# A change to a kernel

A Trainium2 kernel in raw Bass. Each change is traced through the code before it is run; then its result is given, and at the end why.

## The inputs

From the reference program:

~~~python
D_MODEL = 1024
BATCH = 1
SEQ = 256
DEPTH = 1
HEAD_DIM = 64
A_Q_HEADS = 8
A_KV_HEADS = 2
A_WINDOW = 128
B_GROUPS = ((128, 1), (512, 4), (2048, 16))
B_HEADS_PER_GROUP = 8
A_WIDTH = A_Q_HEADS * HEAD_DIM
B_WIDTH = B_HEADS_PER_GROUP * HEAD_DIM
N_BRANCHES = 2
N_BUCKETS = 32
MAX_DISTANCE = 1024
REL_HEADS = A_Q_HEADS + len(B_GROUPS) * B_HEADS_PER_GROUP
PROJ_SIZES = (A_WIDTH, A_KV_HEADS * HEAD_DIM, A_KV_HEADS * HEAD_DIM,
              len(B_GROUPS) * B_WIDTH, len(B_GROUPS) * B_WIDTH, len(B_GROUPS) * B_WIDTH,
              A_WIDTH, B_WIDTH, N_BRANCHES * D_MODEL)
IN_WIDTH = sum(PROJ_SIZES)
EPS = 1e-6
NEG_INF = -1e30
DEPTH_2 = 2
BRANCH_W = D_MODEL // 2
N_BRANCH = 3
NSA_HEADS = 8
NSA_GROUPS = 2
NSA_HPG = NSA_HEADS // NSA_GROUPS
NSA_DH = BRANCH_W // NSA_HEADS
NSA_KV = NSA_GROUPS * NSA_DH
CMP_BLOCK = 32
CMP_STRIDE = 16
CMP_HIDDEN = 2 * NSA_DH
SEL_BLOCK = 64
SEL_TOPK = 8
WINDOW = 512
Q_BLOCK = 128
RET_HEADS = 4
RET_DK = RET_DV // 2
def setup_inputs(seed=0):
    out = dict(first_inputs(seed))
    for name, value in second_inputs(seed + 1).items():
        if name != "x":
            out[name + "_2"] = value
    return out
def setup_inputs(seed=0):
    import zlib
    import numpy as np
    out = dict(_drawn_inputs(seed))
    spreads = {}
    factors = {'norm_gain': 8.0,
     'q_norm_a': 8.0,
     'k_norm_a': 8.0,
     'q_norm_b': 8.0,
     'k_norm_b': 8.0,
     'sink_a': 8.0,
     'b_merge': 8.0,
     'cmp_pe_k_2': 29.328,
     'ret_gn_2': 23.12,
     'conv_b_2': 162.706,
     'conv_ln_b_2': 51.696,
     'rel_table_2': 8.0,
     'norm_mix_2': 8.0,
     'cmp_w1_k_2': 8.0,
     'cmp_w2_k_2': 8.0,
     'cmp_pe_v_2': 8.0,
     'cmp_w1_v_2': 8.0,
     'cmp_w2_v_2': 8.0,
     'conv_w_2': 5.464,
     'conv_ln_g_2': 50.353,
     'norm_mlp_2': 8.0}
    for name, (base, spread) in spreads.items():
        noise = np.random.default_rng([zlib.crc32(name.encode()), seed]).standard_normal(out[name].shape)
        drawn = base * np.exp(spread * noise) if base else spread * noise
        out[name] = jnp.asarray(drawn.astype(out[name].dtype))
    for name, factor in factors.items():
        out[name] = (out[name] * factor).astype(out[name].dtype)
    return out
~~~

## The kernel

This version passes the check below. Parts that the changes do not touch are left out, as marked.

~~~python
from contextlib import ExitStack
import numpy as np
import concourse.bass as bass
from concourse import mybir
F32 = mybir.dt.float32
F32R = mybir.dt.float32r
ALU = mybir.AluOpType
ACT = mybir.ActivationFunctionType
AX = mybir.AxisListType
P = 128
TOKENS, D = 256, 1024
NB = TOKENS // P
KC = D // P
HD = 64
H = 8
HALF = 4 * 512
PAIRS = [0, 4, 1, 5, 2, 6, 3, 7]
SLOTS = 6
HI_SLOTS = 3
# ... lines 20 to 27 left out
TOEP = 3 * P
RUN = 2 * P
A_ROW, B_ROW = 2 * 3 * RUN, 2 * 5 * RUN
ROW = A_ROW + B_ROW + 512
# ... lines 32 to 41 left out
NORMED = ["qa", "kava", "qb0", "qb1", "qb2", "kb0", "kb1", "kb2"]
# ... lines 43 to 45 left out
FIRST_WIDE = ["ga", "gb", "mg0", "mg1", "mg2", "mg3"]
# ... lines 47 to 59 left out
FIRST_HALVES = halves_of(FIRST_PANELS, ())
# ... lines 61 to 63 left out
def transposed(name):
    return [f"{name}{b}" for b in range(NB)]
def by_columns(name):
    return [f"{name}{b}{i}" for i in range(2) for b in range(NB)]
def units_first():
    return [("A", h, 1) for h in PAIRS] + [("B", h, 2) for h in range(H)]
# ... lines 70 to 85 left out
def make_plan(panels, steps, slots, extra):
    steps = list(steps)
    plan = {}
    for p in panels:
        for s in range(KC):
            at = []
# ... lines 92 to 95 left out
            plan[p, s] = at + [(e, 0) for e in extra.get((p, s), [])]
    assert not steps
    return plan
FIRST_PLAN = make_plan(FIRST_WIDE, pair_steps(units_first(), 0), range(KC), {("mg2", 3): ["yA"]})
# ... lines 100 to 107 left out
def plan_tiles(plan, units):
    out = []
    for steps in plan.values():
        for e, u, *g in steps:
            if e == "S":
                out += [score_tile(units[2 * u + i], g[0]) for i in range(2)]
            elif e == "T":
                out += [f"T{units[u][0]}{units[u][1]}{g}" for g in range(units[u][2])]
            elif e in ("R0", "R2"):
                out += [e, f"R{int(e[1]) + 1}"]
            elif e in ("rot", "oR", "cv", "cz", "y", "yA"):
                out += transposed(e)
# ... lines 120 to 128 stand in the diff
def last_half(name, p, halves):
    i = [h for h, _ in halves].index(name)
    return p.startswith("cmpH") or all(q != p for _, q in halves[i + 1:])
def used_before(name, halves):
    i = [h for h, _ in halves].index(name)
# ... lines 134 to 136 left out
class Turns:
    def __init__(self, names, buffers, before=None):
        self.before = before or [0] * buffers
        self.at, count = {}, list(self.before)
        start = sum(self.before)
        for i, n in enumerate(names):
            b = (start + i) % buffers
            self.at[n] = (b, count[b])
            count[b] += 1
        self.after = count
        self.each = [c - b for c, b in zip(count, self.before)]
class Part:
    def __init__(self, tiles, panels, halves, high, names, l):
        self.turns = dict(tile=tiles, panel=panels, half=halves, high=high)
        self.halves = names
        self.l = l
    def turn(self, kind, name):
        t = self.turns[kind]
        b, before = t.at[name]
        return b, before if self.l is None else self.l * t.each[b] + before
# ... lines 157 to 166 left out
def area_map(sizes):
    at, end = {}, 0
    for name, size in sizes:
        at[name] = (end, end + size)
        end += size
    return at, end
AREA_1, END_1 = area_map([
# ... lines 174 to 178 left out
BUCKETS = 32
# ... lines 180 to 184 left out
def within(name, skip, size):
    at = AREA_2[name][0] + skip
# ... lines 187 to 198 left out
LOW_OF_BRANCH = (AREA_2["yc"], AREA_2["brT_lo"], within("L", 0, 1024))
# ... lines 200 to 204 left out
AREA = max(END_1, END_2)
def block_kernel(nc, a, out):
    ctx = ExitStack()
    with ctx:
        def sb(name, *shape):
            return ctx.enter_context(nc.sbuf_tensor(name, [P, *shape], F32))
        def sem(name):
            return ctx.enter_context(nc.semaphore(name))
# ... lines 213 to 216 left out
        ring, ring_lo = both_types("ring", SLOTS + HI_SLOTS, HALF)
        hT_hi = ctx.enter_context(nc.sbuf_tensor("hT_high", [P, KC, TOKENS], F32R))
        hT_lo = ctx.enter_context(nc.sbuf_tensor("hT_low", [P, KC, TOKENS], F32R))
# ... lines 220 to 229 left out
        area, area_r = both_types("area", AREA)
# ... lines 231 to 237 left out
        def head_bias(kind, head, odd):
            at, n = (0, 3) if kind == "A" else (A_ROW, 5)
# ... lines 240 to 245 left out
        def one(name):
            if name == "sga":
                return decay[:, :, :].rearrange("p h t -> p (h t)")
            s, e = AREA_1[name]
            return area[:, s:e]
# ... lines 251 to 253 left out
        def parts(name, at, n):
            s = name[0] + at
            return area_r[:, s:s + n]
# ... lines 257 to 278 left out
        low = stat[:, 223:224]
        rstd_sq = st(232, 2)
        rstd_half = st(234, 2)
        ident_loaded = sem("identity_loaded")
# ... lines 283 to 291 stand in the diff
        par_loaded = sem("layer_parameters_loaded")
        bmerge_loaded = sem("merge_bias_loaded")
        gain_loaded = sem("norm_gain_loaded")
        x_high = sem("operand_high_part_ready")
        En_loaded = sem("layer_bias_loaded")
        E_loaded = [sem(f"head_bias{i}_loaded") for i in range(2)]
        E_used = sem("head_bias_used")
        half_loaded = [sem(f"half{i}_loaded") for i in range(SLOTS)]
        half_used = sem("half_used")
        high_ready = sem("high_part_ready")
# ... lines 302 to 360 left out
        part_1 = Part(TILES_1, PANELS_1, HALVES_1, HIGH_1, FIRST_HALVES, None)
# ... lines 362 to 380 left out
        def width_of(name):
            return 4 * 280 if name.startswith("vsg") else 4 * 256 if name.startswith("kava") else HALF
        def places(part, n):
            if n < len(part.halves):
                name = part.halves[n][0]
                slot, before = part.turn("half", name)
                return name, slot, before, part.turns["high"].at[name][0]
            name = LAYER_HALVES[n - len(part.halves)][0]
            slot, before = HALVES_2.at[name]
            if part.l is not None:
                before = part.l * HALVES_2.each[slot] + (HALVES_2.each[slot] + before)
            return name, slot, before, HIGH_2.at[name][0]
        def past_end(part, n):
            return part.l == LAYERS - 1 and n >= len(part.halves)
        def round_half(act, part, n):
            if past_end(part, n):
                return
            name, slot, before, hi = places(part, n)
            if n >= HI_SLOTS:
# ... lines 400 to 408 stand in the diff
        def round_after(act, part, *used):
            for half in used:
                round_half(act, part, index_of(part, half) + HI_SLOTS)
        def low_half(g, part, n):
            if past_end(part, n):
                return
# ... lines 415 to 420 stand in the diff
                g.tensor_tensor(ring_lo[:, slot, w // 2:w], ring[:, slot, w // 2:w], ring_lo[:, SLOTS + hi, w // 2:w], ALU.subtract)\
                 .then_inc(low_ready, 1)
                return
            g.wait_ge(high_ready, count(part, len(FIRST_HALVES), N_HALVES, n + 1))
            g.tensor_tensor(ring_lo[:, slot, 0:w], ring[:, slot, 0:w], ring_lo[:, SLOTS + hi, 0:w], ALU.subtract).then_inc(low_ready, 1)
        def next_ready(part, i, b):
            return (0 if part.l is None else 4 * (part.l + 1)) + 2 * i + b + 1
        def sorted_columns(t, i, b):
            return t[:, 4 * i:4 * i + 4, :].rearrange("p k (i b s) -> p k b i s", b=NB, s=2)[:, :, b]
        def first_branch_parts(t):
            if t == 0:
                return (parts(AREA_1["qaT"], 0, 1024).rearrange("p (c t) -> p c t", c=4),
                        decay_r[:, :, :])
            return [parts(AREA_1["qbT"], 1024 * i, 1024).rearrange("p (c t) -> p c t", c=4) for i in range(2)]
        def branch_parts(i):
            return [parts(at, skip, 1024).rearrange("p (c t) -> p c t", c=4)
                    for at, skip in ((AREA_2["brT"], 1024 * i), (LOW_OF_BRANCH[i], 0))]
        def hidden_parts():
            return [parts(AREA_2["ffT"], 8192 * i, 8192).rearrange("p (k t) -> p k t", k=32) for i in range(2)]
# ... lines 440 to 443 left out
        def tile_sem(part, name):
            return tile_evicted[part.turn("tile", name)[0]]
        def panel_sem(part, name):
            return panel_evicted[part.turn("panel", name)[0]]
# ... lines 448 to 458 left out
        def normed_out(v, part, i):
# ... lines 460 to 487 left out
            v.sem_inc(y_ready, 1)
# ... lines 489 to 515 left out
                for b in range(NB):
                    to = heads_of_group(y[:, b, :], i)
                    e = v.tensor_tensor(to, to, heads_of_group(yc[:, b, :], i), ALU.add)
                e.then_inc(y_ready, 1)
# ... lines 520 to 531 stand in the diff
                if i >= SLOTS:
                    wait_used(sp, part, part.halves[i - SLOTS][0])
                w = width_of(name)
                sp.dma_start(ring[:, slot, 0:w], source[:, 0:w]).then_inc(half_loaded[slot], 16)
            def load_first(i):
                name = FIRST_HALVES[i][0]
                load_half(part_1, name, a["w_first"][i])
# ... lines 539 to 548 stand in the diff
                load_first(i)
            sp.wait_ge(rows_stored, 16 * 3)
            Es = one("E").rearrange("p (s j) -> p s j", s=2)
            def load_bias(n):
                if n >= 2:
                    sp.wait_ge(E_used, n - 1)
                if n < 4:
                    for i in range(2):
                        for odd in range(2):
                            sp.dma_start(Es[odd:P:2, n % 2, i * TOEP:(i + 1) * TOEP], head_bias("A", n + 4 * i, odd))\
                              .then_inc(E_loaded[n % 2], 16)
                else:
                    for odd in range(2):
                        sp.dma_start(Es[odd:P:2, n % 2, 0:5 * P], head_bias("B", n - 4, odd)).then_inc(E_loaded[n % 2], 16)
            names = [h for h, _ in FIRST_HALVES]
# ... lines 564 to 567 left out
            sp.wait_ge(squares, NB)
            wait_done(sp, tile_done, part_1, "tile", "x11")
            sp.dma_start(x[:, :, :], a["x"].rearrange("(b p) d -> p b d", p=P)).then_inc(x_again, 16)
            used_at = {}
            for slot, steps in enumerate(FIRST_PLAN.values()):
# ... lines 573 to 585 left out
            sp.wait_ge(group_done, 4)
            sp.dma_start(two("En").rearrange("p (h j) -> p h j", h=H), toeplitz()).then_inc(En_loaded, 16)
            sp.dma_start(two("gain"), a["gains"][0].partition_broadcast(P)).then_inc(gain_loaded, 16)
            wait_done(sp, panel_done, part_1, "panel", "br01")
            sp.dma_start(decay[:, :, :], a["decay"]).then_inc(decay_loaded, 16)
            for i in range(SLOTS):
                name = LAYER_HALVES[i][0]
                slot = HALVES_2.at[name][0]
                wait_used(sp, part_1, FIRST_HALVES[len(FIRST_HALVES) - SLOTS + i][0])
                sp.dma_start(ring[:, slot, :], a["w_layers"][i]).then_inc(half_loaded[slot], 16)
            for l in range(LAYERS):
                part = layer(l)
                for i, (name, p) in enumerate(LAYER_HALVES):
                    if i >= SLOTS:
                        load_half(part, name, a["w_layers"][l * N_HALVES + i])
                    if name == "down0/6":
                        sp.wait_ge(squared, l * 8 + 8)
                        sp.dma_start(two("gain"), a["gains"][l + 1].partition_broadcast(P)).then_inc(gain_loaded, 16)
# ... lines 604 to 606 left out
                sp.wait_ge(panel_done[b], before + 1)
                sp.dma_start(par[:, :], a["par"][l + 1]).then_inc(par_loaded, 16)
                for i in range(SLOTS):
                    name = LAYER_HALVES[i][0]
                    slot = HALVES_2.at[name][0]
                    wait_used(sp, part, LAYER_HALVES[len(LAYER_HALVES) - SLOTS + i][0])
                    sp.dma_start(ring[:, slot, :], a["w_layers"][l * N_HALVES + (N_HALVES + i)]).then_inc(half_loaded[slot], 16)
            for b in range(NB):
                sp.wait_ge(result_ready, b + 1)
                sp.dma_start(out.rearrange("(b p) d -> b p d", p=P)[b], tok[:, b, :]).then_inc(stored, 16)
            sp.wait_ge(stored, 32)
            sp.wait_ge(par_loaded, 16 * LAYERS)
            for s in range(SLOTS):
                sp.wait_ge(half_loaded[s], 16 * (HALVES_2.after[s] + (LAYERS - 1) * HALVES_2.each[s]))
        @block.tensor
        def _(pe):
# ... lines 623 to 650 left out
            def rows_out(part, name, of, halves, width=512, plan=None, step=None, ready=None, after={}):
                ps, done = panel_for(part, name)
                for i, half in enumerate(halves):
                    if ready:
                        ready(i)
                    hi, lo = (w[:, 0:4 * width].rearrange("p (k n) -> p k n", k=4) for w in wait_parts(part, half))
# ... lines 657 to 672 left out
            def columns_out(part, name):
                ps, done = panel_for(part, name)
                for i in range(2):
                    hi, lo = (w.rearrange("p (k n) -> p k n", k=KC) for w in wait_parts(part, f"{name}/{i}"))
# ... lines 677 to 683 left out
            def columns_out_by_chunks(part, name, before_last, after):
                ps, done = panel_for(part, name)
                for group in range(2):
                    if group:
                        before_last()
                    for i in range(2):
                        hi, lo = (w.rearrange("p (k n) -> p k n", k=KC) for w in wait_parts(part, f"{name}/{i}"))
# ... lines 691 to 700 left out
            def turn(part, name, source, n=4, rows=P):
                ps, done = tile_for(part, name)
                for i in range(n):
                    mm = pe.transpose(ps[0:rows, i * P:(i + 1) * P], source(i), ident[:, :])
                mm.then_inc(done, 1)
            def turn_columns(part, name, rows, i, ready, base):
                pe.wait_ge(ready, base + (i + 1))
                for b in range(NB):
                    turn(part, f"{name}{b}{i}", lambda c: rows[:, b, (4 * i + c) * P:(4 * i + c + 1) * P])
# ... lines 710 to 712 left out
            def project_merged(part, branch, of, last_chunk, base):
                rows_out(part, branch, of, [f"{branch}/0"], after={2: lambda: turn_columns(part, "m", tok, 0, merged, base)})
# ... lines 715 to 717 left out
            def turn_next(part, i, b):
                pe.wait_ge(h_ready, next_ready(part, i, b))
                turn(part, f"n{b}{i}", lambda c: tok[:, b, (4 * i + c) * P:(4 * i + c + 1) * P])
            def turn_next_at(part, i, at):
                return {at + b: lambda b=b: turn_next(part, i, b) for b in range(NB)}
# ... lines 723 to 728 left out
            part = part_1
            onehot = parts(AREA_1["onehot"], 0, ROW)[0:2 * BUCKETS + 1, :].rearrange("p (t j) -> p t j", t=9)
            tabs = parts(AREA_1["tabs_parts"], 0, 40)[0:2 * BUCKETS + 1, :]
            def keep_clock(n):
# ... lines 733 to 743 stand in the diff
                def product(k, of, w, first=False, last=False):
                    for b in range(NB):
                        mm = pe.matmul(ps[:, b, :], of[:, k, b * P:(b + 1) * P], w[:, k % 4, :], start=first, stop=last)
                    return mm
                for i in range(2):
                    ks = range(4 * i, 4 * i + 4)
                    low, high = (ring_lo[:, s, :].rearrange("p (k n) -> p k n", k=4)
                                 for s in (part.turn("half", f"qa/{i}")[0], SLOTS + part.turn("high", f"qa/{i}")[0]))
                    pe.wait_ge(x_high, 2 * i + NB)
                    if i == 0:
                        pe.wait_ge(first_high, 1)
                    else:
                        pe.wait_ge(high_ready, 2)
                    for k in ks:
# ... lines 758 to 765 stand in the diff
                    if i == 0:
                        pe.wait_ge(first_low, 1)
                    else:
                        pe.wait_ge(low_ready, 2)
                    for k in ks:
                        if k == 2:
                            pe.wait_ge(low_ready, 1)
# ... lines 773 to 782 stand in the diff
                pe.matmul(ps[0:H, :], tabs[:, t * H:(t + 1) * H], onehot[:, i, :], start=True, stop=True).then_inc(done, 1)
            staged = tok[:, :, :].rearrange("p b (s n) -> p b s n", s=2)
            def turn_heads(n):
                p = NORMED[n]
                for b in range(NB):
                    pe.wait_ge(head_normed, NB * n + b + 1)
                    turn(part, f"{p}{b}", lambda c: staged[:, b, n % 2, c * P:(c + 1) * P], n=1 if p == "kava" else 4)
            for n, p in enumerate(FIRST_PANELS[:11]):
                between = {k: lambda i=i: head_bias_row(i) for (q, k), i in BIAS_AT.items() if q == p}
                if p == "qb0":
                    between[5] = lambda: turn_heads(0)
                if p == "qa":
                    first_panel()
                else:
                    rows_out(part, p, of_h, two_halves(p), 256 if p == "kava" else 512, after=between)
                if 2 <= n <= len(NORMED):
                    turn_heads(n - 1)
            qaT, kaT = one("qaT").rearrange("p (c t) -> p c t", c=4), one("kaT")
            qbT = one("qbT").rearrange("p (g c t) -> p g c t", g=3, c=4)
            kbT = one("kbT").rearrange("p (g c t) -> p g c t", g=3, c=4)
            va = one("va").rearrange("p (b n) -> p b n", b=2)
            vb = one("vb").rearrange("p (g b n) -> p g b n", g=3, b=2)
# ... lines 805 to 830 left out
            def open_group(u, base):
                if u % GROUP == 0 and (base is not None or u):
                    pe.wait_ge(group_evicted, u // GROUP if base is None else base + u // GROUP)
# ... lines 834 to 886 left out
            for l in range(LAYERS):
# ... lines 888 to 909 left out
                def compress(i):
                    name, half = (("cmpHk", "w1k"), ("cmpHv", "w1v"))[i]
# ... lines 912 to 971 left out
                def step_layer(e, u, g=0):
                    kind, h, _ = units[u]
# ... lines 974 to 1059 left out
                def turn_last(b):
                    pe.wait_ge(z_ready, l * NB + b + 1)
                    turn(part, f"z{b}1", lambda c: x[:, b, (4 + c) * P:(5 + c) * P])
# ... lines 1063 to 1072 left out
        def _(act):
            def row_squares(b, n):
                return act.activation(tok[:, b, :], x[:, b, :], ACT.Square, accum_out=ss[:, b:b + 1]).then_inc(squares, 1)
            def evict_next(part, i, b):
                ps = tile_of(act, part, f"n{b}{i}")
                act.activation(hT_hi[:, 4 * i:4 * i + 4, b * P:(b + 1) * P], ps[:, :].rearrange("p (c t) -> p c t", c=4),
                               ACT.Copy).then_inc(x_high, 1)
            def finish_next(part):
                for b in range(NB):
                    act.wait_ge(h_ready, next_ready(part, 1, b))
                    if b:
                        act.wait_ge(squares, 2 + 4 * (0 if part.l is None else part.l + 1) + b)
                    act.activation(two("sq")[:, 0:D], x[:, b, :], ACT.Square, accum_out=ss[:, b:b + 1]).then_inc(squares, 1)
# ... lines 1086 to 1095 stand in the diff
            def evict_x(i, b):
                ps = tile_of(act, part, f"x{b}{i}")
                for c in range(4):
# ... lines 1099 to 1116 stand in the diff
            rows_b = rows[:, A_ROW:A_ROW + B_ROW].rearrange("p (s g j) -> p g s j", s=2, g=5)
            def evict_bias_row(t):
                ps = tile_of(act, part, f"bias{t}")
                if t == 8:
                    to, of = rows[:, A_ROW + B_ROW:ROW], ps[0:H, :]
                else:
                    to = rows_a[:, t] if t < 3 else rows_b[:, t - 3]
                    of = ps[0:H, :].rearrange("p (s j) -> p s j", s=2)
                act.activation(to, of, ACT.Copy).then_inc(tile_sem(part, f"bias{t}"), 1)
            def store_bias_rows():
                for last_tile, s, e in ((2, 0, A_ROW), (7, A_ROW, A_ROW + B_ROW), (8, A_ROW + B_ROW, ROW)):
                    for t in range(last_tile - 2, last_tile + 1):
                        b, before = part.turn("tile", f"bias{t}")
                        act.wait_ge(tile_evicted[b], before + 1)
                    act.dma_start(bias_rows[:, s:e], rows[:, s:e]).then_inc(rows_stored, 16)
            squares_of = one("L").rearrange("p (b n) -> p b n", b=4)
            gain = dict(qa=0, kava=1, qb0=2, qb1=2, qb2=2, kb0=3, kb1=3, kb2=3)
            def evict_heads(n):
                p = NORMED[n]
# ... lines 1136 to 1168 left out
            def step_first(e, u, g=0):
# ... lines 1170 to 1176 left out
                elif e == "T":
                    PT = one("PT").rearrange("p (s g j) -> p s g j", s=2, g=2)[:, u % 2]
                    if u >= 2:
                        wait_products(act, part, u - 2)
                    for g in range(n):
                        ps = tile_of(act, part, f"T{kind}{h}{g}")
                        act.activation(PT[:, g, :], ps[:, :], ACT.Copy).then_inc(tile_sem(part, f"T{kind}{h}{g}"), 1)
                elif e == "V" and u + 2 < len(units):
                    exp_first(u + 2)
            for n, p in enumerate(FIRST_PANELS[:17]):
                for s in range(KC):
                    if s == 4:
                        round_after(act, part, f"{p}/0")
                    elif s == 6 and p == "qb0":
                        evict_heads(0)
                    if (p, s) in BIAS_AT:
                        evict_bias_row(BIAS_AT[p, s])
                    for e in FIRST_PLAN.get((p, s), []):
                        step_first(*e)
# ... lines 1196 to 1203 stand in the diff
                        if n >= 1:
                            act.wait_ge(head_sum, NB * (n - 1) + b + 1)
                        act.activation(squares_of[:, b, 0:w], ps[:, b, 0:w], ACT.Square, scale=rstd[:, b:b + 1]).then_inc(head_sq, 1)
                elif p in ("vb0", "vb1", "vb2"):
                    g = int(p[2])
                    to = one("vb").rearrange("p (g b n) -> p g b n", g=3, b=2)
                    for b in range(NB):
                        act.activation(to[:, g, b, :], ps[:, b, :], ACT.Identity, scale=rstd[:, b:b + 1]).then_inc(panel_sem(part, p), 1)
                elif p in ("ga", "gb"):
                    to = one("mgt").rearrange("p (c b n) -> p c b n", c=4, b=2)[:, :, 1, :]
                    for b in range(NB):
                        act.activation(to[:, b + 2 * (p == "gb"), :], ps[:, b, :], ACT.Tanh, scale=rstd_half[:, b:b + 1]).then_inc(gate_tanh, 1)
                else:
                    c = int(p[2])
                    to = one("mgt").rearrange("p (c b n) -> p c b n", c=4, b=2)
                    src = tok[:, :, :].rearrange("p b (s n) -> p b s n", s=2)
                    if c == 0:
                        bg, before = part.turn("panel", "gb")
                        act.wait_ge(panel_evicted[bg], before * 2 + 2)
                    for b in range(NB):
# ... lines 1224 to 1230 stand in the diff
            def evict_merged(part, i):
                for b in range(NB):
                    ps = tile_of(act, part, f"m{b}{i}")
                    if part.l is None:
                        to, of = sorted_columns(hT_hi, i, b), ps[:, :].rearrange("p (c i s) -> p c i s", c=4, s=2)
                    else:
                        to, of = hT_hi[:, 4 * i:4 * i + 4, b * P:(b + 1) * P], ps[:, :].rearrange("p (c t) -> p c t", c=4)
                    act.activation(to, of, ACT.Copy, scale=0.5).then_inc(merged_high, 1)
            round_after(act, part, "br00/0", "br01/0", "br10/0")
            evict_merged(part, 0)
            round_after(act, part, "br11/0")
            evict_merged(part, 1)
            round_after(act, part, "wo0/0", "wo0/1", "wo1/0")
# ... lines 1244 to 1246 left out
            round_after(act, part, "wo1/1")
            for l in range(LAYERS):
                part = layer(l)
                tz = two("tz").rearrange("p (b n) -> p b n", b=2)
                round_after(act, part, "gr/0")
# ... lines 1252 to 1276 left out
                def step_layer(e, u, g=0):
                    kind, h, _ = units[u]
# ... lines 1279 to 1282 left out
                    elif e == "T":
# ... lines 1284 to 1287 left out
                        act.activation(PT, ps[:, 0:3 * P], ACT.Copy).then_inc(tile_sem(part, f"T{kind}{h}0"), 1)
# ... lines 1289 to 1319 left out
                    elif e == "PcT":
                        ps = tile_of(act, part, "PcT")
                        act.activation(two("PcT"), ps[:, :], ACT.Copy).then_inc(tile_sem(part, "PcT"), 1)
                    elif e == "y":
                        for b in range(NB):
                            ps = tile_of(act, part, f"y{b}")
                            act.activation(branch_parts(0)[0][:, :, b * P:(b + 1) * P], ps[:, :].rearrange("p (c t) -> p c t", c=4),
                                           ACT.Copy, scale=0.5).then_inc(y_high, 1)
# ... lines 1328 to 1376 left out
                for i in range(FF_PANELS):
                    round_after(act, part, f"ff{i}/0")
                    act.wait_ge(squares_full, l * 8 + (i + 1))
                    act.activation(hidden_parts()[0][:, 4 * i:4 * i + 4, :], sq[:, i % 2, :].rearrange("p (k t) -> p k t", k=4),
                                   ACT.Copy).then_inc(squares_high, 1)
# ... lines 1382 to 1394 left out
        def _(v):
            part = part_1
            v.memset(one("tabs")[2 * BUCKETS:2 * BUCKETS + 1, :], 1.0).then_inc(pad_ready, 1)
# ... lines 1398 to 1407 left out
            def bias_table_parts():
                whole, split = one("tabs"), parts(AREA_1["tabs_parts"], 0, 40)
                first_copy, second_copy, mask = slice(0, BUCKETS), slice(BUCKETS, 2 * BUCKETS), slice(2 * BUCKETS, 2 * BUCKETS + 1)
                v.wait_ge(table_loaded, 16 * 4)
                v.tensor_copy(split[first_copy, :], whole[first_copy, :]).then_inc(table_parts, 1)
                v.tensor_copy(split[mask, :], whole[mask, :]).then_inc(table_parts, 1)
                v.tensor_copy(split[second_copy, :], whole[second_copy, :])
                v.drain()
                v.tensor_tensor(split[second_copy, :], whole[second_copy, :], split[second_copy, :], ALU.subtract).then_inc(table_parts, 1)
            lows = [0]
            def lows_to(part, half):
                until = index_of(part, half) + HI_SLOTS + 1
                for n in range(lows[0], until):
                    low_half(v, part, n)
                lows[0] = until
# ... lines 1423 to 1433 left out
            def outputs_low(part, name, to, scale, base):
                for b in range(NB):
                    ps = tile_of(v, part, f"{name}{b}")
                    v.wait_ge(y_high, base + (b + 1))
                    bs = slice(b * P, (b + 1) * P)
                    v.scalar_tensor_tensor(to[1][:, :, bs], ps[:, :].rearrange("p (c t) -> p c t", c=4), scale,
                                           to[0][:, :, bs], ALU.mult, ALU.subtract).then_inc(tile_sem(part, f"{name}{b}"), 1)
            def low_tile(part, name, i, b, scale):
                ps = tile_of(v, part, f"{name}{b}{i}")
                ks, bs = slice(4 * i, 4 * i + 4), slice(b * P, (b + 1) * P)
                if part.l is None:
                    lo, of, hi = sorted_columns(hT_lo, i, b), ps[:, :].rearrange("p (c i s) -> p c i s", c=4, s=2), sorted_columns(hT_hi, i, b)
                else:
                    lo, of, hi = hT_lo[:, ks, bs], ps[:, :].rearrange("p (c t) -> p c t", c=4), hT_hi[:, ks, bs]
                v.scalar_tensor_tensor(lo, of, scale, hi, ALU.mult, ALU.subtract).then_inc(tile_sem(part, f"{name}{b}{i}"), 1)
# ... lines 1449 to 1452 left out
            def first_low_tile(i, b):
                v.wait_ge(x_high, 2 * i + b + 1)
                ps = tile_of(v, part, f"x{b}{i}")
                bs = slice(b * P, (b + 1) * P)
                for c in range(4):
                    k = 4 * i + c
# ... lines 1459 to 1476 stand in the diff
            squares_of = one("L").rearrange("p (b n) -> p b n", b=4)
            staged = tok[:, :, :].rearrange("p b (s n) -> p b s n", s=2)
            units = units_first()
            Es = one("E").rearrange("p (s j) -> p s j", s=2)
            def bias_of(u):
                return u // 2 if u < H else u - 4
            def logits_group(u, g):
                kind, h, n = units[u]
                L = one("L").rearrange("p (s b j) -> p s b j", s=2, b=2)[:, u % 2]
# ... lines 1486 to 1493 left out
                for b in range(NB):
                    init = first[:, 12 + h:13 + h] if kind == "A" else low
                    if g == 0:
                        at = backwards(P * (1 - b), TOKENS, end=TOEP * (1 + (u % 2 if kind == "A" else 0)))
                    else:
                        at = backwards(0, TOKENS, end=5 * P)
# ... lines 1500 to 1510 left out
                if kind == "B" or u % 2 == 1:
                    v.sem_inc(E_used, 1)
# ... lines 1513 to 1521 left out
            for n, p in enumerate(FIRST_PANELS[:17]):
                for s in range(KC):
                    if s == 2 and n >= 1:
                        lows_to(part, f"{FIRST_PANELS[n - 1]}/1")
                    elif s == 6:
# ... lines 1527 to 1532 stand in the diff
                        v.wait_ge(head_sq, NB * n + b + 1)
                        if n >= 1:
# ... lines 1535 to 1542 stand in the diff
                        if n >= 2:
                            tile_of(v, part, f"{NORMED[n - 2]}{b}")
                        e = v.scalar_tensor_tensor(staged[:, b, n % 2, 0:nh * HD].rearrange("p (h d) -> p h d", d=HD),
                                                   ps[:, b, 0:nh * HD].rearrange("p (h d) -> p h d", d=HD), rstd[:, b:b + 1],
                                                   hr[:, b, 0:nh].unsqueeze(2).broadcast_to([P, nh, HD]), ALU.mult, ALU.mult)
                        e.then_inc(head_normed, 1)
                        if p == "kava":
                            va = one("va").rearrange("p (b n) -> p b n", b=2)
                            v.tensor_scalar(va[:, b, :], ps[:, b, P:2 * P], rstd[:, b:b + 1], None, ALU.mult)\
                             .then_inc(panel_sem(part, p), 1)
                    if p != "kava":
                        for b in range(NB):
                            v.wait_ge(head_normed, NB * n + b + 1)
                            v.sem_inc(panel_sem(part, p), 1)
                elif p in ("ga", "gb"):
                    ps = panel_of(v, part, p)
                    i = int(p == "gb")
                    t = one("mgt").rearrange("p (c b n) -> p c b n", c=4, b=2)[:, :, 1, :]
                    to = one("sga" if p == "ga" else "sgb").rearrange("p (b n) -> p b n", b=2)
# ... lines 1562 to 1565 left out
                elif p.startswith("mg"):
# ... lines 1567 to 1579 left out
                    for b in range(NB):
                        v.wait_ge(merge_sum, NB * c + b + 1)
                        v.sem_inc(panel_sem(part, p), 1)
            def merge(part, branches, mgt, base, last_branch=None):
                for i in range(branches):
                    for c in range(2):
                        ps = panel_of(v, part, f"br{i}{c}")
                        cs = slice(c * 512, (c + 1) * 512)
# ... lines 1588 to 1606 left out
            def add_columns(part, name, c, scale=None, split=False, ready=None):
                ps = panel_of(v, part, name)
                cs = slice(c * 512, (c + 1) * 512)
                for b in range(NB):
                    if scale is None:
                        v.tensor_tensor(x[:, b, cs], x[:, b, cs], ps[:, b, :], ALU.add).then_inc(panel_sem(part, name), 1)
# ... lines 1613 to 1621 left out
            def gain_columns(part, c, b):
                cs = slice(c * 512, (c + 1) * 512)
                v.tensor_tensor(tok[:, b, cs], x[:, b, cs], two("gain")[:, cs], ALU.mult).then_inc(h_ready, 1)
# ... lines 1625 to 1632 left out
            def next_columns(part, name, c, scale=None):
                add_columns(part, name, c, scale, split=c == 1)
                if c == 0:
                    v.wait_ge(gain_loaded, 16 * (1 if part.l is None else part.l + 2))
# ... lines 1637 to 1659 left out
            for l in range(LAYERS):
# ... lines 1661 to 1759 left out
                def logits_layer(u):
                    kind, h, _ = units[u]
                    mx = mxs[u % 2]
                    L = two("L").rearrange("p (s j) -> p s j", s=2)[:, u % 2]
                    if u >= 2:
                        k2, h2, _ = units[u - 2]
                        tile_of(v, part, f"T{k2}{h2}0")
                        v.sem_inc(taken, 1)
# ... lines 1768 to 1770 left out
                    v.sem_inc(taken, 1)
# ... lines 1772 to 1865 left out
                def step_layer(e, u, g=0):
# ... lines 1867 to 1869 left out
                    elif e in ("T", "V"):
# ... lines 1871 to 1874 left out
                        if j == TAPS - 1:
                            v.sem_inc(conv_ready, 1)
# ... lines 1877 to 1894 left out
                    elif e == "oR":
                        for b in range(NB):
                            ps = tile_of(v, part, f"oR{b}")
                            hi, lo = branch_parts(1)
# ... lines 1899 to 1908 left out
                    elif e == "cv":
# ... lines 1910 to 1917 left out
                        for b in range(NB):
                            v.tensor_scalar(staged[:, b, 1, :], pss[b][:, :], cna[:, b, 0:1], crs[:, b:b + 1], ALU.subtract, ALU.mult)
                            v.drain().then_inc(tile_sem(part, f"cv{b}"), 1)
                            v.sem_inc(conv_normed, 1)
# ... lines 1922 to 1936 left out
                def conv_branch():
# ... lines 1938 to 1940 left out
                    hi, lo = parts(AREA_2["brT"], 2048, 1024), parts(LOW_OF_BRANCH[2], 0, 1024)
                    v.tensor_copy(hi, two("z"))
                    v.drain()
                    v.tensor_tensor(lo, two("z"), hi, ALU.subtract).then_inc(branch_ready, 1)
# ... lines 1945 to 1963 left out
                hi, lo = hidden_parts()
# ... lines 1965 to 1984 left out
                for i in range(FF_PANELS - 1):
                    lows_to(part, f"down0/{i}")
                update = next_columns if l < LAYERS - 1 else add_columns
                update(part, "down0", 0, rstd_sq)
                for i in (FF_PANELS - 1, FF_PANELS, FF_PANELS + 1):
                    lows_to(part, f"down{i // FF_PANELS}/{i % FF_PANELS}")
                if l < LAYERS - 1:
                    next_low(part, 0)
                for i in range(2, FF_PANELS - 1):
                    lows_to(part, f"down1/{i}")
# ... lines 1995 to 1997 left out
                lows_to(part, f"down1/{FF_PANELS - 1}")
# ... lines 1999 to 2003 left out
        @block.gpsimd
        def _(g):
            def inverse_root(to, of, scale, out_sem, shape_power):
                g.sem_inc(taken, 1)
# ... lines 2008 to 2015 stand in the diff
            g.wait_ge(rstd_root, 1)
            g.tensor_scalar(rstd_half, rstd, 0.5, None, ALU.mult).then_inc(rstd_ready, 1)
            for n, p in enumerate(NORMED):
                nh = 2 if p == "kava" else 8
# ... lines 2020 to 2074 left out
def rope_table():
    half = HD // 2
# ... lines 2077 to 2090 left out
def pack(inputs):
# ... lines 2092 to 2101 left out
    for c in range(2):
        cs = slice(512 * c, 512 * c + 512)
# ... lines 2104 to 2106 left out
    w_first = np.stack([pad_half(halves[p][int(n.split("/")[1])]) for n, p in FIRST_HALVES])
    w_layers, par = [], []
    for l in range(LAYERS):
        w = f["w_in_2"][l]
        at = dict(kc=512, vc=640, ks=768, vs=896, kw=1024, vw=1152)
# ... lines 2112 to 2119 left out
        for c in range(2):
            cs = slice(512 * c, 512 * c + 512)
# ... lines 2122 to 2143 left out
    return dict(
        x=f["x"][0], w_first=w_first, w_layers=np.stack(w_layers), par=np.stack(par),
        first=np.concatenate([by_partition(f["norm_gain"][0]), gains, np.tile(f["sink_a"][0:1], (P, 1))], 1),
        rel_bias=f["rel_bias"], rel_table=f["rel_table_2"], b_merge=f["b_merge"][0].reshape(-1),
# ... lines 2148 to 2162 left out
~~~

## The check

Each version is built for the chip and then run in the instruction-level simulator with its race detector on. The run must end, and the outputs must be finite and agree with the reference within bounds. A version can fail by a data race, a semaphore race, a deadlock, NaN or inf, wrong values, a read of memory that it has not written, or a refusal by the build. The simulator fills memory that was never written with NaN and refuses most reads of bytes that still belong to an earlier tile.

## Change 1, to the kernel above

~~~diff
--- before.py
+++ after.py
@@ -120,9 +120,9 @@
             elif e not in ("V", "ro0", "ro1"):
                 out.append(e)
     return out
-BIAS_AT = {("kava", 6): 0, ("kava", 7): 1, **{("qb0", k): k + 2 for k in range(5)}, ("qb0", 6): 7, ("qb0", 7): 8}
-FIRST_TILES = (by_columns("x") + [f"bias{i}" for i in range(7)] + transposed("qa") + ["bias7", "bias8"]
-               + [t for p in NORMED[1:] for t in transposed(p)] + plan_tiles(FIRST_PLAN, units_first())
+BIAS_AT = {**{("qb0", k): k - 2 for k in (2, 3, 4)}, ("qb0", 6): 3, ("qb0", 7): 4, **{("qb1", k): k + 5 for k in range(4)}}
+FIRST_TILES = (by_columns("x") + [f"bias{i}" for i in range(3)] + transposed("qa") + [f"bias{i}" for i in range(3, 5)]
+               + transposed("kava") + [f"bias{i}" for i in range(5, 9)] + [t for p in NORMED[2:] for t in transposed(p)] + plan_tiles(FIRST_PLAN, units_first())
                + transposed("yB") + by_columns("m") + by_columns("n"))
 LAYER_TILES = (["rs"] + plan_tiles(LAYER_PLAN, units_layer())
                + by_columns("m") + by_columns("z") + by_columns("n"))
@@ -283,9 +283,11 @@
         first_loaded = sem("first_gains_loaded")
         table_loaded = sem("bias_tables_loaded")
         onehot_loaded = sem("bucket_rows_loaded")
+        onehot_rounded = sem("bucket_rows_rounded")
         table_parts = sem("bias_table_parts_ready")
         rope_loaded = sem("rotation_loaded")
-        x_loaded = [[sem(f"columns{i}_of_x{b}_loaded") for b in range(NB)] for i in range(2)]
+        x_loaded = [sem(f"x{b}_loaded") for b in range(NB)]
+        first_half_loaded = sem("first_chunks_of_weights_loaded")
         x_again = sem("x_in_natural_order_loaded")
         first_high = sem("high_part_of_first_chunks_ready")
         first_low = sem("low_part_of_first_chunks_ready")
@@ -400,9 +402,6 @@
                 wait_used(act, part, part.halves[n - HI_SLOTS][0])
             act.wait_ge(half_loaded[slot], before * 16 + 16)
             w = width_of(name)
-            if part.l is None and n == 0:
-                act.activation(ring_lo[:, SLOTS + hi, w // 2:w], ring[:, slot, w // 2:w], ACT.Copy).then_inc(high_ready, 1)
-                return
             act.activation(ring_lo[:, SLOTS + hi, 0:w], ring[:, slot, 0:w], ACT.Copy).then_inc(high_ready, 1)
         def index_of(part, half):
             return [h for h, _ in part.halves].index(half)
@@ -415,6 +414,7 @@
             name, slot, _, hi = places(part, n)
             w = width_of(name)
             if part.l is None and n == 0:
+                g.wait_ge(first_high, 1)
                 g.tensor_tensor(ring_lo[:, slot, 0:w // 2], ring[:, slot, 0:w // 2], ring_lo[:, SLOTS + hi, 0:w // 2], ALU.subtract)\
                  .then_inc(first_low, 1)
                 g.wait_ge(high_ready, 1)
@@ -520,12 +520,9 @@
         @block.sync
         def _(sp):
             sorted_x = a["x"].rearrange("(i b s) d -> b i s d", b=NB, s=2)
-            def load_x(i):
-                for b in range(NB):
-                    cs = slice(i * 512, (i + 1) * 512)
-                    sp.dma_start(x[:, b, cs], sorted_x[b][:, :, cs]).then_inc(x_loaded[i][b], 16)
             sp.dma_start(first[:, :], a["first"]).then_inc(first_loaded, 16)
-            load_x(0)
+            sp.dma_start(x[:, 0, :], sorted_x[0]).then_inc(x_loaded[0], 16)
+            sp.dma_start(x[:, 1, :], sorted_x[1]).then_inc(x_loaded[1], 16)
             def load_half(part, name, source):
                 i = [h for h, _ in part.halves].index(name)
                 slot = part.turn("half", name)[0]
@@ -539,10 +536,18 @@
                 if name == "mg0/0":
                     sp.dma_start(one("mgt").rearrange("p (c b n) -> p c b n", c=4, b=2)[:, :, 0, :],
                                  a["b_merge"].rearrange("(c n) -> c n", c=4).partition_broadcast(P)).then_inc(bmerge_loaded, 16)
-            load_first(0)
-            load_x(1)
-            for i in range(1, SLOTS):
+            slot = part_1.turn("half", "qa/0")[0]
+            sp.dma_start(ring[:, slot, 0:HALF // 2], a["w_first"][0][:, 0:HALF // 2]).then_inc(first_half_loaded, 16)
+            sp.dma_start(ring[:, slot, HALF // 2:HALF], a["w_first"][0][:, HALF // 2:HALF]).then_inc(half_loaded[slot], 16)
+            for i in range(1, 4):
                 load_first(i)
+            sp.dma_start(one("onehot")[0:2 * BUCKETS + 1, :], a["onehot"]).then_inc(onehot_loaded, 16)
+            for i in range(4, SLOTS):
+                load_first(i)
+            for copy in range(2):
+                tabs = one("tabs")[BUCKETS * copy:BUCKETS * (copy + 1), :]
+                sp.dma_start(tabs[:, 0:32], a["rel_bias"]).then_inc(table_loaded, 16)
+                sp.dma_start(tabs[:, 32:40], a["rel_table"]).then_inc(table_loaded, 16)
             sp.dma_start(rope[:, :, :, :], a["rope"]).then_inc(rope_loaded, 16)
             sp.dma_start(par[:, :], a["par"][0]).then_inc(par_loaded, 16)
             for i in range(SLOTS, 20):
@@ -733,11 +738,11 @@
                 for _ in range(n):
                     pe.matmul(tile[TILES - 1][:, 0:TOKENS], tok[:, 0, 0:P], tok[:, 0, 0:TOKENS], start=True, stop=True)
             pe.wait_ge(pad_ready, PADS)
-            keep_clock(4)
+            keep_clock(2)
             pe.wait_ge(ident_loaded, 16)
             def turn_x(i):
                 for b in range(NB):
-                    pe.wait_ge(x_loaded[i][b], 16)
+                    pe.wait_ge(x_loaded[b], 16)
                     turn(part, f"x{b}{i}", lambda c: x[:, b, (4 * i + c) * P:(4 * i + c + 1) * P])
             def first_panel():
                 ps, done = panel_for(part, "qa")
@@ -758,8 +763,6 @@
                         if k == 2:
                             pe.wait_ge(high_ready, 1)
                         product(k, hT_hi, high, first=k == 0)
-                    if i == 0:
-                        turn_x(1)
                     columns_ready(part, "x", i)
                     for k in ks:
                         product(k, hT_lo, high)
@@ -773,10 +776,11 @@
                         mm = product(k, hT_hi, low, last=k == KC - 1)
                     mm.then_inc(half_used if i == 0 else done, 1)
             turn_x(0)
-            keep_clock(6)
+            keep_clock(2)
+            turn_x(1)
             def head_bias_row(i):
                 if i == 0:
-                    pe.wait_ge(onehot_loaded, 16)
+                    pe.wait_ge(onehot_rounded, 2)
                     pe.wait_ge(table_parts, 3)
                 t = (0, 0, 0, 1, 1, 1, 2, 3, 4)[i]
                 ps, done = tile_for(part, f"bias{i}")
@@ -1086,10 +1090,6 @@
                     evict_next(part, 1, b)
             part = part_1
             act.dma_start(ident[:, :], a["ident"]).then_inc(ident_loaded, 16)
-            for copy in range(2):
-                tabs = one("tabs")[BUCKETS * copy:BUCKETS * (copy + 1), :]
-                act.dma_start(tabs[:, 0:32], a["rel_bias"]).then_inc(table_loaded, 16)
-                act.dma_start(tabs[:, 32:40], a["rel_table"]).then_inc(table_loaded, 16)
             act.wait_ge(pad_ready, PADS)
             act.activation(brs[:, 0, 0:1], zero, ACT.Identity)
             act.wait_ge(first_loaded, 16)
@@ -1099,18 +1099,19 @@
                     k = 4 * i + c
                     e = act.activation(hT_hi[:, k, b * P:(b + 1) * P], ps[:, c * P:(c + 1) * P], ACT.Identity, scale=first[:, k:k + 1])
                 e.then_inc(x_high, 1)
+            for i in range(2):
+                for b in range(NB):
+                    evict_x(i, b)
+            for n in range(1, HI_SLOTS):
+                round_half(act, part, n)
             for b in range(NB):
-                evict_x(0, b)
-            round_half(act, part, 0)
-            for b in range(NB):
-                evict_x(1, b)
-            round_half(act, part, 1)
-            for b in range(NB):
+                act.wait_ge(x_loaded[b], 16)
+                row_squares(b, b)
+            def round_bucket_rows():
+                act.wait_ge(onehot_loaded, 16)
                 for i in range(2):
-                    act.wait_ge(x_loaded[i][b], 16)
-                row_squares(b, b)
-            for n in range(2, HI_SLOTS):
-                round_half(act, part, n)
+                    of = slice(AREA_1["onehot"][0] + i * ROW // 2, AREA_1["onehot"][0] + (i + 1) * ROW // 2)
+                    act.activation(area_r[0:2 * BUCKETS + 1, of], area[0:2 * BUCKETS + 1, of], ACT.Copy).then_inc(onehot_rounded, 1)
             start = AREA_1["L"][0] + 1024
             rows = area[0:H, start:start + ROW]
             rows_a = rows[:, 0:A_ROW].rearrange("p (s g j) -> p g s j", s=2, g=3)
@@ -1196,8 +1197,10 @@
                 ps = panel_of(act, part, p)
                 if n == 0:
                     act.wait_ge(rstd_ready, 1)
-                elif n == 2:
+                elif n == 3:
                     store_bias_rows()
+                if n == 0:
+                    round_after(act, part, "qa/1")
                 if n < len(NORMED):
                     for b in range(NB):
                         w = P if p == "kava" else 512
@@ -1224,7 +1227,10 @@
                         act.wait_ge(merge_sum, NB * c + NB)
                         act.activation(to[:, c, b, :], src[:, b, c % 2, :], ACT.Tanh, scale=0.5)\
                            .then_inc(merge_tanh, 1)
-                round_after(act, part, f"{p}/1")
+                if n == 0:
+                    round_bucket_rows()
+                else:
+                    round_after(act, part, f"{p}/1")
                 if 2 <= n <= len(NORMED):
                     evict_heads(n - 1)
             evict_outputs(1)
@@ -1459,18 +1465,19 @@
                     e = v.scalar_tensor_tensor(hT_lo[:, k, bs], ps[:, c * P:(c + 1) * P], first[:, k:k + 1], hT_hi[:, k, bs],
                                                ALU.mult, ALU.subtract)
                 e.then_inc(tile_sem(part, f"x{b}{i}"), 1)
+            name, slot, _, hi = places(part, 0)
+            def first_rounded(i):
+                at = slice(i * HALF // 2, (i + 1) * HALF // 2)
+                v.wait_ge(half_loaded[slot] if i else first_half_loaded, 16)
+                v.tensor_copy(ring_lo[:, SLOTS + hi, at], ring[:, slot, at]).then_inc(high_ready if i else first_high, 1)
             first_low_tile(0, 0)
-            name, slot, before, hi = places(part, 0)
-            v.wait_ge(half_loaded[slot], 16)
-            v.tensor_copy(ring_lo[:, SLOTS + hi, 0:HALF // 2], ring[:, slot, 0:HALF // 2])
-            v.drain().then_inc(first_high, 1)
+            for i in range(2):
+                first_rounded(i)
             first_low_tile(0, 1)
             low_half(v, part, 0)
             for b in range(NB):
                 first_low_tile(1, b)
-            low_half(v, part, 1)
-            bias_table_parts()
-            for n in range(2, HI_SLOTS):
+            for n in range(1, HI_SLOTS):
                 low_half(v, part, n)
             v.wait_ge(rstd_ready, 1)
             lows[0] = HI_SLOTS
@@ -1527,6 +1534,10 @@
                         lows_to(part, f"{p}/0")
                     for e in FIRST_PLAN.get((p, s), []):
                         step_first(*e)
+                if n == 0:
+                    lows_to(part, "qa/1")
+                elif n == 1:
+                    bias_table_parts()
                 if n < len(NORMED):
                     nh = 2 if p == "kava" else 8
                     for b in range(NB):
@@ -1535,8 +1546,6 @@
                             v.wait_ge(head_rstd, n)
                         v.tensor_reduce(hs[:, b, 0:nh], squares_of[:, b, 0:nh * HD].rearrange("p (h d) -> p h d", d=HD),
                                         AX.X, ALU.add).then_inc(head_sum, 1)
-                    if n == 0:
-                        lows_to(part, "qa/1")
                     ps = panel_of(v, part, p)
                     v.wait_ge(head_rstd, n + 1)
                     for b in range(NB):
@@ -2008,8 +2017,6 @@
                 g.tensor_scalar(to, of, scale, EPS, ALU.mult, ALU.add)
                 g.drain()
                 g.tensor_tensor(to, to, shape_power, ALU.pow).then_inc(out_sem, 1)
-            g.wait_ge(half_loaded[0], 16)
-            g.dma_start(parts(AREA_1["onehot"], 0, ROW)[0:2 * BUCKETS + 1, :], a["onehot"]).then_inc(onehot_loaded, 16)
             g.wait_ge(pad_ready, PADS)
             g.wait_ge(squares, 2)
             inverse_root(rstd, ss, 1.0 / D, rstd_root, half_power[:, 0:2])
~~~

### Trace

1. The diff, in order.
- `BIAS_AT` and `FIRST_TILES`: bias rows 0–4 move to `qb0`, rows 5–8 to `qb1`. This touches PSUM tile turns.
- Semaphores: `onehot_rounded` and `first_half_loaded` are new. `x_loaded` becomes one per row block.
- `round_half`: the special case for n = 0 goes (ScalarE increment of `high_ready`).
- `low_half`: adds a wait on `first_high`.
- sync: whole-row x loads, `qa/0` in two pieces, and the one-hot and table loads.
- PE: shorter `keep_clock`, `turn_x(1)` earlier, wait on `onehot_rounded`.
- ScalarE: all four evictions first, then halves 1 and 2, `round_bucket_rows`, and `store_bias_rows` at n = 3.
- VectorE: `first_rounded(0)` and `first_rounded(1)` write the high part of `qa/0` and increment `first_high` and `high_ready`. `lows_to` and `bias_table_parts` move.
- gpsimd: the one-hot load goes.

2. Tile turns. The new list is x00, x10, x01, x11, bias0–2, qa0, qa1, bias3, bias4, kava0, kava1, bias5–8, and then the rest. PE in `qb0` emits bias 0, 1, 2 at k = 2, 3, 4, `turn_heads(0)` at 5, and bias 3, 4 at 6, 7. `turn_heads(1)` follows at n = 2. `qb1` emits 5, 6, 7, 8 at k = 0..3, then `turn_heads(2)`. This matches. ScalarE runs `evict_heads(0)` at s = 6 before the bias row of that step, so its order matches too.

3. x loads. `turn_x(i)` waits `x_loaded[b]` ≥ 16, and one DMA of the whole row block gives 16. `row_squares(b, b)` waits the same. The reload of x waits `squares` ≥ 2 and `x11` done. No byte of x is read early.

4. Does `keep_clock(2)` between the two `turn_x` calls damage a tile or race on `tok`? It writes `tile[TILES - 1]`. x00 and x10 take tiles 0 and 1, and TILES is in a line left out. The previous code put a `keep_clock` after `turn_x(0)` as well, so placement relative to x00 and x10 is unchanged. The new `turn_x(1)` comes after it on PE, where the Trainium skill says matmuls complete in program order. ScalarE overwrites `tok` in `row_squares` only after `evict_x(1, 1)`, which needs x11 done and hence the earlier matmuls done. This closes.

5. One-hot rows. ROW = 1536 + 2560 + 512 = 4608. `round_bucket_rows` covers [0, 2304) and [2304, 4608) of 65 partitions, each with an increment. PE waits `onehot_rounded` ≥ 2, so both pieces are in. ScalarE waits `onehot_loaded` ≥ 16 first, and the in-place copy reads and writes the same element. The old DMA cast on gpsimd; the new one goes F32 to F32 on the sync queue, so no HWDGE cast arises.

6. Tables. Four DMAs add 64 and `bias_table_parts` waits `16 * 4`. It runs on VectorE at n = 1, and PE first needs it in `qb0` (n = 2). VectorE at that point depends only on `kava`, which PE finishes first. There is no cycle.

7. `lows_to(part, "qa/1")` now precedes the head sums. It goes up to n = 4 (until = 1 + 3 + 1 = 5). Half 3 is rounded by `round_after(qa/0)` at s = 4. Half 4 is rounded by the moved `round_after(qa/1)`, which ScalarE issues before the squares of this panel. Half 4 needs half 1 used, which comes with PE finishing `qa`. VectorE waits for ScalarE and ScalarE does not wait for VectorE's head sums before that point. `rstd_ready` comes from gpsimd after two `squares`, which ScalarE issues earlier. No deadlock.

8. `store_bias_rows` at n = 3 follows the eviction of bias 8 at s = 3 of `qb1`, so all nine rows exist. The rows are now stored one panel later and live longer at `L + 1024`. `squares_of[:, b]` for b = 0, 1 uses L columns 0–1023 if L is 2048 wide. What `evict_heads` writes and the area map are left out, so nothing is concluded.

9. High part of `qa/0`. VectorE issues, after `first_low_tile(0, 0)`:
`v.wait_ge(half_loaded[slot] if i else first_half_loaded, 16)`
`v.tensor_copy(...).then_inc(high_ready if i else first_high, 1)`.
So `first_high` reaches 1 after columns 0–1023, and VectorE's one increment of `high_ready` means columns 1024–2047. PE waits `first_high` ≥ 1 for k = 0, 1, and `high_ready` ≥ 1 at k = 2. The two pieces match k = 0, 1 (2 × 512 columns) and k = 2, 3.

10. Who else increments `high_ready`? ScalarE: `for n in range(1, HI_SLOTS): round_half(act, part, n)`, each ending `.then_inc(high_ready, 1)`. Previously n = 0 was also ScalarE's, so value 1 could only mean `qa/0`, by that engine's FIFO order. Now value 1 can come from VectorE (second part of `qa/0`) or from ScalarE (`qa/1`).

11. Does anything order ScalarE's `qa/1` after VectorE's `qa/0`? `round_half(act, part, 1)` takes no `wait_used`, since 1 < HI_SLOTS = 3, and waits only `half_loaded` of its own slot ≥ 16. Before it stand four `evict_x` calls, each waiting only for a PE transpose. Those transposes wait for x, the identity and a free tile. With four tiles or more, x11 takes a fresh tile. With three, x11 would take tile 0 and wait for x00's eviction, which VectorE signals in `first_low_tile(0, 0)`, before `first_rounded`. Neither case puts `first_rounded(1)` ahead of ScalarE.

12. Could the DMAs give the order? `qa/0`'s second piece is issued before `qa/1` on the sync queue. The Trainium skill on DMA says completion is not FIFO per issuing engine, and the two use different semaphores. Even with data landed in order, VectorE may still be in its copy when ScalarE finishes. So no order.

13. Consequence by hand. Take `half_loaded[0]` = `half_loaded[1]` = 16 with VectorE still in `first_rounded(0)`. ScalarE finishes `qa/1` and `high_ready` = 1. PE passes `pe.wait_ge(high_ready, 1)` at k = 2 once `first_high` = 1, and reads `ring_lo[:, SLOTS + hi, 1024:2048]` unwritten or half written. VectorE's own wait `g.wait_ge(high_ready, 1)` in `low_half(v, part, 0)` can be met by ScalarE too, leaving its read of its own copy unguarded; the skill says the VectorE DRAIN does not make such a read safe.

14. Later waits: i = 1 waits `high_ready` ≥ 2. Half 2's increment also comes from ScalarE, so 2 may be reached by halves 1 and 2 without VectorE's. For PE at i = 1, `qa/1` is in by then since ScalarE's first increment is its. `low_half(v, part, 1)` waits for 2 behind VectorE's own increment in program order. The clear fault is the wait for 1.

15. Remaining places: `first_low` has one source. `x_high` is ScalarE's alone; PE waits 2 and 4, and `first_low_tile` waits 2i + b + 1 in eviction order. These hold.

16. Weighing. Deadlock, space and legality show nothing. The one fault found is `high_ready` fed by two unordered engines while waits for 1 mean one specific increment. That is a wait different increments can meet, independent of whether a given schedule reads stale data. It arises early, in the first panel, before any output exists. If the schedule itself let ScalarE win, it could appear as an unordered or unwritten read, but the semaphore race is the more general form. The forecast is a semaphore race on `high_ready`.

Verdict before the run: it fails with a semaphore race (chance of passing: 20 in 100).

### Result

The version failed with a semaphore race.

~~~text
SemaphoreRace: Activation (I-7824) increments semaphore 128:high_part_ready from 1 to 2 and is not ordered after DVE (I-9120)'s wait for it >= 1, which can be met by DVE (I-9110) (incremented it to 1) and also by this update: on hardware the wait may pass after either.
~~~

## Trying a fix

Steps 10 to 13 found this: Activation I-7824 rounds `qa/1`, DVE I-9110 the second piece of `qa/0`, and I-9120 is `low_half`'s wait for 1. The repair orders ScalarE's increments after VectorE's; one ScalarE wait does so and keeps every later count.

~~~diff
--- before.py
+++ after.py
@@ -1103,4 +1103,5 @@
                 for b in range(NB):
                     evict_x(i, b)
+            act.wait_ge(high_ready, 1)
             for n in range(1, HI_SLOTS):
                 round_half(act, part, n)
~~~

Only VectorE can bring `high_ready` to 1, and every ScalarE increment then follows it, so the waits for 1 and 2 each name fixed halves. VectorE's rounding needs only the two loads and `x00`, which ScalarE evicts before its new wait, so no cycle appears. The total count stays. What remains is a second fault behind the first, chiefly in the later storing of the bias rows, whose area map is left out. Chance of passing: 82 in 100.

The patched version passed the check.

The run confirms that the one ScalarE wait removes the semaphore race and brings no deadlock and no fault in the bias rows; the patched version was not run on a chip. The patch cures the fault: PE's wait at `k == 2` is mended by the same line. It gives up an overlap, since ScalarE can no longer round `qa/1` and half 2, or start `row_squares`, before VectorE has rounded both pieces of `qa/0`.

## Why change 1 failed

The deciding rule is the message's: the wait may pass after either update. An increment that a wait does not count is safe when it is ordered after the wait, or after the increments that the wait counted. Before change 1, ScalarE rounded the second piece of `qa/0` and then `qa/1`, so its queue order kept the two increments apart.

A chip could be harmed (not run): PE could read columns 1024–2047 of the high part before VectorE writes them, and the Trainium skill's VectorE page says its DRAIN does not make a same-engine read-after-write safe. That page also reports that one intervening VectorE op removed the stale read, and the ops of `first_low_tile(0, 1)` stand between the copy and `low_half`, so the PE read is the likelier harm.

The trace in hindsight. Steps 10, 11 and 13 decided it, and they hold. Step 11 rested on the left-out `TILES`: it treated three and four or more. With two, x11 would wait for x10's eviction in `first_low_tile(0, 1)`, after `first_rounded(1)`, and the order would exist. The message, reporting no order, settles that doubt. Step 1 is wrong on a side point: bias rows 2 to 4 already stood in `qb0` and only move to later chunks of it, and nothing turned on this. Step 8 left the map of `L` open; the patched version keeps those lines, so the simulator check raises nothing there. In step 14 each way of reaching 2 includes `qa/1`, so the data that those waits guard is in.

To carry over. When a change moves one increment of a counting semaphore to another engine, list every incrementer and check, for each wait, that every increment it does not count is ordered after the wait or after the increments it counts. If not, add one of these orders, or give the moved producer its own semaphore and adjust the waits that counted it.
